# A change to a kernel

A Trainium2 kernel in raw Bass. Each change is traced through the code before it is run; then its result is given, and at the end why.

## The inputs

From the reference program:

~~~python
D_MODEL = 1024
BATCH = 1
SEQ = 1024
DEPTH = 2
GRID_W = 64
CTX_LEN = 256
ATT_HEADS = 8
ATT_KV_HEADS = 2
ATT_HEAD_DIM = 64
ATT_WIDTH = ATT_HEADS * ATT_HEAD_DIM
KV_WIDTH = ATT_KV_HEADS * ATT_HEAD_DIM
WINDOW = 128
BLOCK = 128
ROPE_BASE = 10000.0
M_HEADS = 4
M_HEAD_DIM = 128
M_WIDTH = M_HEADS * M_HEAD_DIM
CONV_K = 5
CHUNK = 128
N_DIR = 2
MIX_WIDTH = ATT_WIDTH + M_WIDTH
EPS = 1e-6
SPLIT_SIZES = (ATT_WIDTH, KV_WIDTH, KV_WIDTH, ATT_WIDTH, M_WIDTH, M_WIDTH, M_WIDTH, M_WIDTH, M_WIDTH, N_DIR * M_HEADS, N_DIR * M_HEADS)
IN_COLS = 2 * ATT_WIDTH + 2 * KV_WIDTH + 5 * M_WIDTH + 2 * N_DIR * M_HEADS
DEPTH_2 = 1
MIX_WIDTH_2 = D_MODEL
N_MIXERS = 4
GROUP_WIDTH = MIX_WIDTH_2 // N_MIXERS
ATT_HEADS_2 = 4
ATT_VDIM = GROUP_WIDTH // ATT_HEADS_2
ATT_QK = ATT_VDIM // 2
Q_BLOCK = 128
CONV_WIDTH = 31
CONV_GROUPS = 4
FNET_GROUPS = 4
SGU_CHUNK = 128
SGU_GROUPS = 4
D_FF = 4 * D_MODEL
A_COLS = 3 * GROUP_WIDTH
B_COLS = 2 * GROUP_WIDTH
C_COLS = GROUP_WIDTH
def setup_inputs(seed=0):
    out = dict(first_inputs(seed))
    for name, value in second_inputs(seed + 1).items():
        if name != "x":
            out[name + "_2"] = value
    return out
def setup_inputs(seed=0):
    import zlib
    import numpy as np
    out = dict(_drawn_inputs(seed))
    spreads = {}
    factors = {'norm_g': 4.315, 'conv_b': 24.695, 'sink': 8.0, 'head_g': 5.747}
    for name, (base, spread) in spreads.items():
        noise = np.random.default_rng([zlib.crc32(name.encode()), seed]).standard_normal(out[name].shape)
        drawn = base * np.exp(spread * noise) if base else spread * noise
        out[name] = __import__('jax').numpy.asarray(drawn.astype(out[name].dtype))
    for name, factor in factors.items():
        out[name] = (out[name] * factor).astype(out[name].dtype)
    return out
~~~

## The kernel

This version passes the check below. Parts that the changes do not touch are left out, as marked.

~~~python
from contextlib import ExitStack
import numpy as np
import concourse.bass as bass
from concourse import mybir
F32 = mybir.dt.float32
BF16 = mybir.dt.bfloat16
F16 = mybir.dt.float16
F32R = mybir.dt.float32r
ACT = mybir.ActivationFunctionType
ALU = mybir.AluOpType
AX_X = mybir.AxisListType.X
P = 128
D_MODEL = 1024
KT = D_MODEL // P
SEQ, CTX = 1024, 256
NX, NC = SEQ // P, CTX // P
# ... lines 17 to 19 left out
HEADS, KV, DH = 8, 2, 64
# ... lines 21 to 32 left out
GW = D_MODEL // 4
# ... lines 34 to 36 left out
TERMS = 3 * 32
ROWS2 = TERMS + 2 * NX
# ... lines 39 to 50 left out
def host_constants():
    f = np.float32
    out = {"ident": np.eye(P, dtype=f)}
    rot = np.zeros((P, P), f)
# ... lines 55 to 59 left out
    sel = np.zeros((36, 2 * MH, P), f)
# ... lines 61 to 64 left out
    sel_hl = np.zeros((100, 2 * MH, P), f)
    sel_hl[0:36], sel_hl[64:100] = sel, sel
    out["sel_hl"] = sel_hl
    pick = np.zeros((2, 2, P), f)
    pick[0, 0], pick[1, 1] = 1.0, 1.0
    out["pick"] = pick
    s, t = np.arange(P)[:, None], np.arange(P)[None, :]
    out["tri"] = np.stack([np.where(s <= t, 0.0, BIG), np.where(s >= t, 0.0, BIG)], 1).astype(f)
    half = DH // 2
    inv = (10000.0 ** (-np.arange(0, half, 2, dtype=f) / f(half))).astype(f)
    tok = np.arange(SEQ)
    ang = np.concatenate([np.tile((tok // 64).astype(f)[None] * inv[:, None], (2, 1)),
                          np.tile((tok % 64).astype(f)[None] * inv[:, None], (2, 1))], 0)
    ang = np.tile(ang.astype(f), (2, 1)).astype(np.float64)
    out["cos"], out["sin"] = np.cos(ang).astype(f), np.sin(ang).astype(f)
    q, k = np.arange(P)[:, None], np.arange(WIN)[None, :] - P
    band = np.abs(q - k) <= P
    mask = np.zeros((P, NX, WIN), f)
    for b in range(NX):
        kpos = b * P + k
        mask[:, b] = np.where(band & (kpos >= 0) & (kpos < SEQ), 0.0, -BIG)
    out["wmask"] = mask[:, (0, 1, NX - 1)]
    out["alibi"] = np.abs(np.arange(P)[:, None] - np.arange(P)[None, :]).astype(np.float16)
    slopes = 2.0 ** (-8.0 * (np.arange(4) + 1) / 4)
    tile, pos = np.arange(NX)[:, None], np.arange(SEQ)[None, :]
# ... lines 90 to 98 stand in the diff
    fold = np.zeros((SEQ // 4, SEQ))
    rest, even, odd = n[0:SEQ // 4, None], 2 * np.arange(half // 2 + 1)[None, :], 2 * np.arange(half // 2)[None, :] + 1
    for at, table, freq in ((0, np.cos, even), (257, np.sin, even[:, 1:-1]), (512, np.cos, odd), (768, np.sin, odd)):
        fold[:, at:at + freq.shape[1]] = table(2 * np.pi * ((rest * freq) % SEQ) / SEQ)
    fold[0, 768:] = np.sin(np.pi * odd[0] / 2)
    out["dft_s"] = fold.reshape(2, P, SEQ).transpose(1, 0, 2).astype(f)
    c = np.arange(DH)
    ang = 2 * np.pi * ((c[:, None] * c[None, :]) % DH) / DH
    norm = (SEQ * DH) ** -0.5
    diag = np.eye(P // DH)
    out["dft_c"] = np.stack([np.kron(diag, np.cos(ang) * norm), np.kron(diag, -np.sin(ang) * norm)], 1).astype(f)
    out["mean64"] = np.kron(diag, np.full((DH, DH), 1.0 / DH)).astype(f)
    high, low = np.repeat([1, 1, 0, 0], 32), np.repeat([0, 0, 1, 0], 32)
    rows, four = np.arange(P)[:, None, None], np.arange(4)[None, :, None]
    copy = rows == 32 * four + np.arange(P)[None, None, :] % 32
    rep_q = np.stack([copy * high, copy * low], 2).astype(f)
    copy = rows[:, :, 0] % 32 == np.arange(P)[None, :] % 32
    high, low = np.repeat([1, 0, 1, 0], 32), np.repeat([0, 1, 0, 0], 32)
    out["rep"] = np.concatenate([rep_q, np.stack([copy * high, copy * low], 1).astype(f)[:, None]], 1)
# ... lines 118 to 124 left out
def host_layout(inputs):
    f = np.float32
    def rows(w):
        return w.reshape(w.shape[0] // P, P, w.shape[1]).transpose(1, 0, 2)
    def cols(v):
        v = v.reshape(v.shape[:-1] + (v.shape[-1] // P, P))
# ... lines 131 to 135 left out
    o["wmask"] = (o["wmask"].view(np.uint32) >> 16).astype(np.uint16)
    o["xall"] = np.concatenate([i["x"][0], i["ctx"][0]], 0).reshape(NTILE, P, D_MODEL)
    o["cc"] = np.stack([cols(i["c"][0]), cols(i["c_ctx"])], 2)
    o["w_ada"] = i["w_ada"].reshape(DEPTH, KT, P, 3 * D_MODEL)
    b_ada = np.zeros((DEPTH, P, 2, 512), f)
# ... lines 141 to 144 left out
    o["norm_g"], o["conv_b"], o["head_g"] = cols(i["norm_g"]), cols(i["conv_b"]), cols(i["head_g"])
    o["conv_w"] = cols(i["conv_w"]).transpose(0, 1, 3, 2)
    gate = np.zeros((36, DEPTH, 2), f)
# ... lines 148 to 152 left out
    o["sink"] = spread(i["sink"].reshape(DEPTH, KV, HEADS // KV).transpose(0, 2, 1).reshape(DEPTH, HEADS))
# ... lines 154 to 156 left out
    for w in i["w_in"]:
        aq, ak, av, az, mq, mk, mv, mo, mz, mi, mf, _ = np.split(w, cut, 1)
        for kept, m in zip(w_tm, (mz, mo, mv[:, 0:3 * MD], np.concatenate([mv[:, 3 * MD:], av, mi, mf], 1))):
            kept.append(rows(m))
        q, z = [[np.concatenate([m[:, DH * j:DH * (j + 1)], m[:, DH * (j + 4):DH * (j + 5)]], 1) for j in range(4)] for m in (aq, az)]
        w_ft.append(np.stack([rows(m) for m in [ak] + q + z + sum([np.split(m, 4, 1) for m in (mq, mk)], [])]))
# ... lines 163 to 165 left out
    heads = i["w_out"][:, 0:HEADS * DH].reshape(DEPTH, KV, HEADS // KV, DH, D_MODEL).transpose(0, 2, 1, 3, 4)
    paired = np.concatenate([heads.reshape(DEPTH, HEADS * DH, D_MODEL), i["w_out"][:, HEADS * DH:]], 1)
    o["w_out"] = np.stack([rows(w) for w in paired])
# ... lines 169 to 171 left out
    o["w_uv2"], o["w_v2"] = rows(np.concatenate([hu, hvv], 1)), rows(hv)
    o["w_ft2"] = np.stack([rows(m[:, at:at + P]) for m, at in ((hg, 0), (ha, 0), (hg, P), (ha, P), (hk, 0), (hk, P), (hq, 0), (hq, P), (hc, 0), (hc, P))])
    o["w_out2"] = np.stack([rows(b) for b in np.split(two["w_out"], 2, 1)])
    o["w_up"] = np.stack([rows(b) for b in np.split(two["w_up"], D_FF // FG, 1)])
    o["w_down"] = np.stack([rows(b) for b in np.split(two["w_down"], D_FF // FG, 0)])
# ... lines 177 to 179 left out
    o["dw_w"] = cols(two["conv_dw_w"]).transpose(0, 2, 1)
    for name, src in (("dw_b", "conv_dw_b"), ("cln_g", "conv_ln_g"), ("cln_b", "conv_ln_b"), ("pw_b", "conv_pw_b"), ("fnet_b", "fnet_b")):
        o[name] = cols(two[src])
    o["pw_w"] = rows(two["conv_pw_w"])
    fw = np.zeros((P, 2, P), f)
    for g in range(4):
        at = DH * (g % 2)
        fw[at:at + DH, g // 2, at:at + DH] = two["fnet_w"][g]
    o["fnet_w"] = fw
# ... lines 189 to 192 left out
def build(nc, A, out):
    with ExitStack() as ctx:
        def sb(name, shape, dt=F32):
            return ctx.enter_context(nc.sbuf_tensor(f"{name}_sb", shape, dt))
        ident = sb("ident", [P, P])
        rot = sb("rot", [P, P])
        small = sb("small", [P, SMALL])
        sel = small[0:36, 0:1024].rearrange("p (n m) -> p n m", n=2 * MH)
        tri = sb("tri", [P, 2, P])
        ident_bf = sb("ident_bf", [P, P], BF16)
        cc = sb("cc", [P, KT, 2])
        scc = sb("scc", [P, KT, 32])
        mod = sb("mod", [P, 2, 2 * KT])
        norm_g = sb("norm_g", [P, DEPTH, KT])
        mod_scale = sb("mod_scale", [P, 2, KT])
        pick = small[:, 1024 + 3 * NTILE * 36:][:, 0:2 * P].rearrange("p (v m) -> p v m", v=2)
        gate_rows = small[:, 0:D_MODEL]
        conv_w = sb("conv_w", [P, DEPTH, KT, CONV_K])
        conv_b = sb("conv_b", [P, DEPTH, KT])
        gate_b = sb("gate_b", [36, DEPTH, 2])
        head_g = sb("head_g", [P, DEPTH, MH])
        sink = sb("sink", [P, DEPTH, HEADS])
        neg_sink = sb("neg_sink", [P, DEPTH, HEADS])
        minus_half = sb("minus_half", [P, MH])
        k_scale = sb("k_scale", [P, 1])
        stat = sb("stat", [P, 4, 8])
        cols = small[:, 1024:1024 + 3 * NTILE * 36].rearrange("p (n t r) -> p n t r", n=3, t=NTILE)
        decay_b = sb("decay_b", [P, 2 * MH, NTILE])
        m_state = sb("m_state", [36, 16])
        m_dec = sb("m_dec", [36, NTILE])
        lsum = sb("lsum", [P, 2, HEADS])
        neg_max = sb("neg_max", [P, 2, HEADS])
        row_max = sb("row_max", [P, 2, HEADS])
# ... lines 226 to 232 stand in the diff
        QT, KR, CST, ROWS, TRIG, ROPE, ACC = 26112, 31232, 33920, 36504, 39064, 41112, 42904
        def shaped(v, shape):
            if len(shape) == 1:
                return v
            names = "abcde"[:len(shape)]
            return v.rearrange(f"p ({' '.join(names)}) -> p {' '.join(names)}",
                               **{c: s for c, s in zip(names[1:], shape[1:])})
        def part(at, *shape):
            n = int(np.prod(shape))
            assert at + n <= ARENA, (at, shape)
            return shaped(arena[:, at:at + n], shape)
        def rounded(name, at, *shape):
            n = int(np.prod(shape))
            assert at + n <= ARENA, (at, shape)
            return shaped(nc.alloc_sbuf_tensor_at(f"{name}_sb", [P, n], F32R, offset=arena_at + 4 * at)[:, :], shape)
        def apart(name, at, *shape):
            n = int(np.prod(shape))
            assert at + n <= ARENA, (at, shape)
            return shaped(nc.alloc_sbuf_tensor_at(f"{name}_sb", [P, n], F32, offset=arena_at + 4 * at)[:, :], shape)
        xn_hi, xn_lo = rounded("xn1_hi", XH, KT, NTILE, P), rounded("xn1_lo", XL, KT, NTILE, P)
# ... lines 253 to 258 left out
        tm_raw = [apart(f"tm_raw{b}", TW + 8192 * (b % 2), KT, n) for b, n in enumerate(TM_WIDTH)]
        tm_lo = [rounded(f"tm_lo{b}", TW + 8192 * (b % 2), KT, n) for b, n in enumerate(TM_WIDTH)]
        tm_hi = [rounded(f"tm_hi{b}", TW + 8192 * (b % 2) + 4096, KT, n) for b, n in enumerate(TM_WIDTH)]
        xt = [part(TS + 1024 * u, D_MODEL) for u in range(3)]
        xm = [apart(f"xm{u}", TS + 3072 + 2048 * u, KT, 2 * P) for u in range(2)]
# ... lines 264 to 268 left out
        ft_lo = [rounded(f"ft_lo{u}", TW + 2048 * u, KT, P) for u in range(2)]
        ft_hi = [rounded(f"ft_hi{u}", TW + 2048 * u + 1024, KT, P) for u in range(2)]
# ... lines 271 to 280 left out
        row_hl = [rounded(f"row_hl{n}", ROWS + NTOK * n, NTOK) for n in range(2)]
        sel_raw, sel_hl = part(ROWS + 4 * NTOK, 2 * MH, P), rounded("sel_hl", ROWS + 4 * NTOK, 2 * MH, P)
# ... lines 283 to 285 left out
        q_hl = [[rounded(f"q_hl{u}{g}", XH + 6400 + 1024 * u + 512 * g, 4, P) for g in range(KV)] for u in range(2)]
        az_st = [part(XH + 8704 + 512 * u, 4, P) for u in range(2)]
        k_hi = rounded("k1_hi", XL, P + KV * NTOK)
        k_lo = rounded("k1_lo", KR, P + KV * NTOK)
# ... lines 290 to 299 left out
        w_out, w_out_lo = apart("w_out_raw", QT, KT, D_MODEL), rounded("w_out_lo", QT, KT, D_MODEL)
        w_out_hi = [rounded(f"w_out_hi{n}", at, 4, D_MODEL) for n, at in enumerate((XL, ACC + 2048))]
        att_hi = [rounded(f"att_hi{t}", ROWS + 2560 + 512 * t, 4, P) for t in range(2)]
        att_lo = [rounded(f"att_lo{t}", ROWS + 3584 + 512 * t, 4, P) for t in range(2)]
        mix_hi = [rounded(f"mix_hi{u}", XL + 5120 + 1024 * u, KT, P) for u in range(2)]
        mix_lo = [rounded(f"mix_lo{u}", XL + 7168 + 1024 * u, KT, P) for u in range(2)]
# ... lines 306 to 316 left out
        ps = ctx.enter_context(nc.psum_tensor("ps", [P, 8, 512], F32))
        ps_flat = ps[:, :, :].rearrange("p b n -> p (b n)")
        X2, XNT, YT, W2, M2 = 0, 8192, 16384, 24576, 32768
        x_res = part(X2, NX, D_MODEL)
        xp_hi, xp_lo = rounded("xp_hi", XNT, KT, SEQ), rounded("xp_lo", YT, KT, SEQ)
        y_t = apart("y_t", YT, KT, SEQ)
        nx_s = [part(M2 + 1024 * u, D_MODEL) for u in range(2)]
        uv_raw, uv_lo = apart("uv_raw", ROWS + 1024, KT, 2 * GW), rounded("uv_lo", ROWS + 1024, KT, 2 * GW)
        uv_hi = rounded("uv_hi", W2 + 4096, KT, 2 * GW)
        g_row, x_first = apart("g_row", ROWS + 5120, D_MODEL), apart("x_first", ACC + 7336, D_MODEL)
        v_raw, v_lo, v_hi = part(W2 + 4096, KT, GW), rounded("v_lo", W2 + 4096, KT, GW), rounded("v_hi", W2 + 6144, KT, GW)
        f2_raw = [part(W2 + 2048 * u, KT, P) for u in range(2)]
        f2_lo = [rounded(f"f2_lo{u}", W2 + 2048 * u, KT, P) for u in range(2)]
        f2_hi = [rounded(f"f2_hi{u}", W2 + 2048 * u + 1024, KT, P) for u in range(2)]
        sig = [part(M2 + 1024 * u, SEQ) for u in range(2)]
        v_sq = part(M2 + 2048, NX, GW)
        dw_acc = part(M2 + 4096, 2, SEQ)
        z_pad = part(M2 + 6144, 2, SEQ + DW_K - 1)
        z_flat = part(M2 + 6144, 2, SEQ)
        c2_t = part(M2 + 8256, 2, SEQ)
        uv_tm = part(M2 + 10304, NX, 2 * GW)
        v2_tm = part(M2 + 14400, NX, GW)
        o_sq = apart("o_sq", M2 + 14400, 2, SEQ)
# ... lines 340 to 346 stand in the diff
        rep_raw = part(W2 + 6144, 5, 2, P)
        rep = rounded("rep", W2 + 6144, 5, 2, P)
        rep_q, rep_k = rep[:, 0:4], rep[:, 4]
        HALF = SEQ // 2
        QUAR = SEQ // 4
        dft_s = part(YT + 2048, 2, SEQ)
        c_sum, c_diff = part(M2 + 16448, 2, HALF), part(M2 + 17472, 2, HALF)
        folded = part(M2, 4, 2, QUAR)
        turned = part(YT + 6144, 2, QUAR + 1)
        u_tm = part(M2 + 2048, 4, 2, 2, P)
        odd = [apart(f"odd{j}", M2 + 16448 + 512 * j, HALF) for j in range(2)]
        wo_raw = [apart(f"wo_raw{c}", at, KT, 512) for c, at in enumerate((XNT, W2))]
        wo_lo = [rounded(f"wo_lo{c}", at, KT, 512) for c, at in enumerate((XNT, W2))]
        wo_hi = [rounded(f"wo_hi{c}", at + 4096, KT, 512) for c, at in enumerate((XNT, W2))]
        y_lo, y_hi = rounded("y_lo", YT, KT, SEQ), rounded("y_hi", M2 + 8256, KT, SEQ)
        nx_s2 = [part(M2 + 16448 + 1024 * u, D_MODEL) for u in range(2)]
        xn2_hi, xn2_lo = rounded("xn2_hi", M2 + 8256, KT, SEQ), rounded("xn2_lo", YT, KT, SEQ)
        w_up = [part(M2 + 4096 * u, KT, FG) for u in range(2)]
        w_up_hi = [rounded(f"w_up_hi{u}", M2 + 4096 * u + 2048, KT, FG) for u in range(2)]
        w_up_lo = [rounded(f"w_up_lo{u}", M2 + 4096 * u, KT, FG) for u in range(2)]
        w_down, w_down_hi = part(W2, FG // P, D_MODEL), rounded("w_down_hi", W2 + 2048, FG // P, D_MODEL)
        w_down_lo = rounded("w_down_lo", W2, FG // P, D_MODEL)
        w_last = part(M2, FG // P, D_MODEL)
        w_last_hi, w_last_lo = [w.rearrange("p k n -> p (k n)").rearrange("p (k n) -> p k n", k=FG // P) for w in (w_up_hi[0], w_up_lo[0])]
        h_at = (W2 + 4096, XNT)
        h_raw = [part(at, FG // P, SEQ) for at in h_at]
        h_hi = [rounded(f"h_hi{u}", at + 2048, FG // P, SEQ) for u, at in enumerate(h_at)]
        h_lo = [rounded(f"h_lo{u}", at, FG // P, SEQ) for u, at in enumerate(h_at)]
# ... lines 375 to 382 stand in the diff
        lam_s = sb("lam_s", [P, 2])
        sub_g = sb("sub_g", [P, 1])
        at2 = 0
        def small_part(*shape):
            nonlocal at2
            n = int(np.prod(shape))
# ... lines 389 to 394 left out
        slope = small_part(4 * P // 2).bitcast(F16).rearrange("p (h q) -> p h q", h=4)
        pw_w, fnet_w, dft_c = small_part(2, GW), small_part(2, P), small_part(2, P)
# ... lines 397 to 414 left out
        def first_block_layer(l, block, sems):
# ... lines 416 to 434 left out
            ada_after = ada_sems("after", 2) if l < DEPTH - 1 else None
# ... lines 436 to 504 left out
            def _(sp):
# ... lines 506 to 520 left out
                def modulation():
                    def load_block(first):
                        at, to = slice(4 * first, 4 * first + 4), (tm_w[0], tm_w_end)[first]
# ... lines 524 to 671 left out
            def _(pe):
# ... lines 673 to 685 left out
                def ada_turn(s, rows, bank):
                    pe.wait_ge(s["row"], 1)
                    for f in range(4):
                        mm = pe.transpose(ps[:, bank, f * P:(f + 1) * P], rows[:, f * P:(f + 1) * P], ident[:, :])
# ... lines 690 to 798 left out
                def attention(l):
# ... lines 800 to 802 left out
                    def scores(s, b, u, h, n_win):
# ... lines 804 to 815 left out
                        ctx = slice(P + g * NTOK + SEQ, P + (g + 1) * NTOK)
# ... lines 817 to 869 left out
                    last = layer_tiles(l) - 1
                    values(last, 3, WIN if last < NX else 0)
                    spread_inverse(last, last % 2)
# ... lines 873 to 1013 left out
            def _(dve):
# ... lines 1015 to 1024 left out
                def rows_of(s, of, rows, bias, bank):
                    dve.wait_ge(s["b_ld"], 16)
                    dve.wait_ge(s["use"], KT)
                    dve.tensor_tensor(rows, ps[:, bank, :], bias[:, 0, :], ALU.add).then_inc(s["row"], 1)
# ... lines 1029 to 1037 left out
                def gate_rows_of(s, bias, bank):
                    dve.wait_ge(s["use"], 2 * KT)
                    for j in range(2):
                        at = slice(32 * j, 32 * j + 2)
# ... lines 1042 to 1049 left out
                def low_piece(n):
                    at = slice(2 * n, 2 * n + 2)
# ... lines 1052 to 1151 left out
                def rope(l, r, n, u, dest, ctx_dest):
                    if ctx_dest is not None:
                        dve.wait_ge(ft_ev[l], n + 1)
                        for at, rows in ctx_dest:
                            dve.tensor_copy(at, cst[u][rows, SEQ:NTOK])
# ... lines 1157 to 1160 left out
                    for at, rows in dest:
                        ins = dve.tensor_tensor(at, rope_a[u][rows, :], rope_b[u][rows, :], ALU.add)
                    ins.then_inc(ft_rope[l], 1)
                def gate_scans(l):
# ... lines 1165 to 1167 left out
                    fwd, bwd = slice(0, MH), slice(32, 32 + MH)
# ... lines 1169 to 1218 left out
                def ft(l):
# ... lines 1220 to 1222 left out
                    halves = [slice(g * DH, (g + 1) * DH) for g in range(KV)]
                    everything = slice(0, P)
# ... lines 1225 to 1251 left out
                    for n in range(3):
                        dve.wait_ge(g_tr[l], n + 1)
                        dve.tensor_copy(cols[:, n].rearrange("p t r -> p (t r)"), ps[:, n, 0:36 * NTILE]).then_inc(g_cols[l], 1)
                    dve.wait_ge(g_tr[l], 4)
                    dve.tensor_copy(decay_b[:, :, :].rearrange("p n j -> p (n j)"), ps[:, 3, 0:2 * MH * NTILE]).then_inc(g_cols[l], 1)
                def attention(l):
# ... lines 1258 to 1307 left out
                    def rows(g):
                        return slice(g * DH, (g + 1) * DH)
                    def split_keys(g):
                        own, other, at = rows(g), rows(1 - g), slice(P + g * NTOK, P + (g + 1) * NTOK)
# ... lines 1312 to 1326 left out
                    last = layer_tiles(l) - 1
                    invert(last, last % 2)
                    gate_out(last, last % 2)
                    divide(last)
                def mlstm(l):
# ... lines 1332 to 1339 left out
                    def before(n, d, tile):
# ... lines 1341 to 1344 left out
                        a_col = cols[:, 0].rearrange("p t r -> p (t r)")
# ... lines 1346 to 1362 left out
                    def denominators(n, d, tile):
# ... lines 1364 to 1370 left out
                        ch(dve, dve.tensor_tensor(den[:, d, 2, :], den[:, d, 1, :], cols[:, 2, tile, 32 * d:32 * d + MH], ALU.max))
# ... lines 1372 to 1460 left out
            def _(act):
# ... lines 1462 to 1466 left out
                def high_piece(n):
                    at = slice(2 * n, 2 * n + 2)
# ... lines 1469 to 1610 left out
                def attention(l):
# ... lines 1612 to 1632 left out
                    for g in range(KV):
                        own, at = slice(g * DH, (g + 1) * DH), slice(P + g * NTOK, P + (g + 1) * NTOK)
# ... lines 1635 to 1638 left out
                def mlstm(l):
                    nt = layer_tiles(l)
                    def weigh_keys(n, d, tile):
# ... lines 1642 to 1644 left out
                        w_col = cols[:, 1].rearrange("p t r -> p (t r)")
# ... lines 1646 to 1729 left out
            def _(pool):
# ... lines 1731 to 1751 left out
                def attention(l):
                    def split_queries(b):
                        for g in range(KV):
# ... lines 1755 to 1758 left out
                            own, other, q = slice(g * DH, (g + 1) * DH), slice((1 - g) * DH, (2 - g) * DH), q_hl[b % 2][g]
# ... lines 1760 to 1765 left out
                    own, at = slice(DH, P), slice(P + NTOK, P + 2 * NTOK)
# ... lines 1767 to 1772 left out
                    for b in range(2, layer_tiles(l)):
# ... lines 1774 to 1782 left out
                        elif b % 2 == 0:
                            zeros = v_tm[32:64, 0:1, :].to_broadcast([32, NTILE, P])
                            pool.tensor_copy(row_hl[n][32:64, :].rearrange("p (t n) -> p t n", n=P), zeros).then_inc(m_zero, 1)
# ... lines 1786 to 1841 left out
                attention(l)
                mlstm(l)
                output(l)
        def second_block(number, block, sems):
            def sem(name):
                sems.append(nc.alloc_semaphore(name=f"{name}_{number}"))
                return sems[-1]
# ... lines 1849 to 1855 stand in the diff
            CONST2_ALL = 16 * len(CONST2)
            setup2, lam_sum, lam_e, sub_ready = sem("setup2"), sem("lam_sum"), sem("lam_e"), sem("sub_ready")
            x_ld = [sem(f"x_ld{t}") for t in range(NX)]
            norm_sems = {n: {k: sem(f"n{n}_{k}") for k in ("sq", "ms", "rs", "xs", "tr", "ev_act", "ev_dve")} for n in ("1", "2", "f")}
            uv_high, uv_low, v_ld, v_high, v_low = [sem(n) for n in ("uv_high", "uv_low", "v_ld", "v_high", "v_low")]
            f2_ld, f2_high, f2_low, f2_mm = [sem(f"f2_ld{u}") for u in range(2)], sem("f2_high"), sem("f2_low"), sem("f2_mm")
            cv_sig, cv_pad, cv_z, cv_acc = sem("cv_sig"), sem("cv_pad"), sem("cv_z"), sem("cv_acc")
            cv_tap = [sem(f"cv_tap{j}") for j in range(2)]
            c_ev, v_mm, v_ev, uv_mm, uv_ev = [sem(n) for n in ("c_ev", "v_mm", "v_ev", "uv_mm", "uv_ev")]
            kq_ev = sem("kq_ev")
            ln_act, ln_rs, ln_v = Chain(sem("ln_act")), sem("ln_rs"), sem("ln_v")
# ... lines 1867 to 1872 stand in the diff
            d_w, d_t, d_t_act, d_pv, d_y = [sem(n) for n in ("d_w", "d_t", "d_t_act", "d_pv", "d_y")]
            d_chain = Chain(sem("d_chain"))
            o_square, o_eps, o_var, o_ln, o_rs, o_done = [sem(n) for n in ("o_square", "o_eps", "o_var", "o_ln", "o_rs", "o_done")]
            rep_ld, rep_round, kq_lo_ev, rep_mm, rep_ev, q_mm, kb_ld, kb_ev = [sem(n) for n in ("rep_ld", "rep_round", "kq_lo_ev", "rep_mm", "rep_ev", "q_mm", "kb_ld", "kb_ev")]
            tab_ld, c_fold = sem("tab_ld"), sem("c_fold")
            FOLD_ALL = 12
            SIDE = (4, 5, 7, 6)
# ... lines 1880 to 1904 left out
            def _(sp):
# ... lines 1906 to 1916 left out
                for view, name in CONST2:
# ... lines 1918 to 1920 left out
                sp.dma_start(k_base[TERMS:ROWS2, :], A["alibi_k"]).then_inc(kb_ld, 16)
# ... lines 1922 to 1969 left out
            def _(pe):
# ... lines 1971 to 1979 left out
                def ft_tile(n):
                    pe.wait_ge(f2_low, n + 1)
                    u, pair = n % 2, (0, 1, 2, 3, 2, 3, 0, 1, 0, 2)[n]
                    for c in range(2):
                        to, cols = ps[:, 2 * pair + c, :], slice(512 * c, 512 * (c + 1))
                        for k in range(KT):
                            pe.matmul(to, f2_hi[u][:, k, :], xp_hi[:, k, cols], start=k == 0, stop=False)
                            pe.matmul(to, f2_hi[u][:, k, :], xp_lo[:, k, cols], start=False, stop=False)
                            mm = pe.matmul(to, f2_lo[u][:, k, :], xp_hi[:, k, cols], start=False, stop=k == KT - 1)
                    mm.then_inc(f2_mm, 1)
                def tm_terms(to, t, k, w_hi, w_lo):
                    rows = slice(t * P, (t + 1) * P)
                    pe.matmul(to, xp_hi[:, k, rows], w_hi[:, k, :], start=k == 0, stop=False)
                    pe.matmul(to, xp_hi[:, k, rows], w_lo[:, k, :], start=False, stop=False)
                    return pe.matmul(to, xp_lo[:, k, rows], w_hi[:, k, :], start=False, stop=k == KT - 1)
                def projections():
# ... lines 1996 to 2027 left out
                    pe.wait_ge(rep_round, 1)
# ... lines 2029 to 2032 left out
                    for n in range(2, 4):
                        pe.wait_ge(rep_ev, n - 1)
                        repeat_keys(n)
                    pe.wait_ge(kq_lo_ev, 3)
                    ft_tile(N_C)
                    for n in range(4, 6):
                        pe.wait_ge(rep_ev, n - 1)
                        repeat_keys(n)
                    pe.wait_ge(kq_lo_ev, 4)
# ... lines 2042 to 2049 stand in the diff
                    for c in range(2):
                        at = ps[0:TERMS, 2 * pair + c, :]
# ... lines 2052 to 2078 stand in the diff
                        mm.then_inc(d_s[m], 1)
                    def turn_p(s, h):
                        pe.wait_ge(d_w, s + 1)
                        if not isinstance(s, int) or s > 0:
                            pe.wait_ge(d_t_act, s)
                        for n in range(NX):
                            mm = pe.transpose(ps[:, 4 + n // 4, (n % 4) * P:(n % 4 + 1) * P], prob2[h % 2][0][:, n * P:(n + 1) * P], ident[:, :])
                        mm.then_inc(d_t, 1)
                    def values(b, p, half):
                        if half == 0:
# ... lines 2089 to 2091 left out
                        for n in range(4 * half, 4 * half + 4):
# ... lines 2093 to 2096 left out
                        if half == 1:
                            mm.then_inc(d_pv, 1)
                    def query_block(b, u):
                        last, first = b == NX - 1, b == 0
                        for h in range(4):
                            s = 4 * b + h
                            following = (s + 2, b, u, h + 2) if h < 2 else (s + 2, b + 1, 1 - u, h - 2)
                            more = h < 2 or not last
                            if more:
                                scores(*following, 0)
                            turn_p(s, h)
                            if more:
                                scores(*following, 1)
                            if h >= 2:
# ... lines 2111 to 2124 stand in the diff
                    for j in range(2):
                        pe.wait_ge(d_e[j], 4 * NX)
                        group_mean(dw_acc, j, mu_mm)
                    for half in range(2):
                        values(NX - 1, 1, half)
                def group_mean(src, n, done):
                    for c in range(2):
                        mm = pe.matmul(ps[:, 2 * n + c, :], mean64, src[:, n, 512 * c:512 * (c + 1)], start=True, stop=True)
                    mm.then_inc(done, 1)
                def mixers():
                    pe.wait_ge(d_q, 2 * NX)
                    for j in range(2):
                        for m in range(2):
                            mm = pe.matmul(ps[:, 7, (2 * j + m) * P:(2 * j + m + 1) * P], dft_c[:, m, :], fnet_w[:, j, :], start=True, stop=True)
# ... lines 2139 to 2183 left out
                    def pointwise(c):
                        for e in range(2):
                            for k in range(2):
                                mm = pe.matmul(ps[:, 2 * e + c, :], pw_w[:, k, e * P:(e + 1) * P], z_flat[:, k, 512 * c:512 * (c + 1)],
# ... lines 2188 to 2197 left out
                    for n in range(4):
                        pe.wait_ge(dft_odd, n // 2 + 1)
                        pe.wait_ge(dft_y, n // 2 + 1)
                        half, j = n // 2, n % 2
                        for i in range(4):
                            mm = pe.transpose(ps[:, SIDE[n], i * P:(i + 1) * P], uv_tm[:, 4 * half + i, j * P:(j + 1) * P], ident[:, :])
                        mm.then_inc(sg_tr, 1)
                    pointwise(1)
                def output():
                    def product(t, u):
                        rows = slice(t * P, (t + 1) * P)
# ... lines 2209 to 2211 left out
                        for c in range(2):
# ... lines 2213 to 2215 left out
                            for k in range(KT):
                                pe.matmul(to, y_hi[:, k, rows], wo_hi[c][:, k, :], start=k == 0, stop=False)
                                pe.matmul(to, y_hi[:, k, rows], wo_lo[c][:, k, :], start=False, stop=False)
                                mm = pe.matmul(to, y_lo[:, k, rows], wo_hi[c][:, k, :], start=False, stop=k == KT - 1)
# ... lines 2220 to 2224 left out
                def mlp():
                    def up_terms(at, u, n, cols):
                        for k in range(KT):
                            hi, lo = w_up_hi[u][:, k, n * P:(n + 1) * P], w_up_lo[u][:, k, n * P:(n + 1) * P]
                            pe.matmul(at, hi, xn2_hi[:, k, cols], start=k == 0, stop=False)
                            pe.matmul(at, hi, xn2_lo[:, k, cols], start=False, stop=False)
                            mm = pe.matmul(at, lo, xn2_hi[:, k, cols], start=False, stop=k == KT - 1)
                        return mm
                    def first_up():
                        pe.wait_ge(up_lo, 1)
                        for c in range(2):
                            pe.wait_ge(norm_sems["2"]["ev_dve"], 4 * c + 4)
                            for n in range(FT):
                                if c == 0:
                                    pe.wait_ge(x_add, NX - 1 + n)
                                mm = up_terms(ps[:, 4 + 2 * n + c, :], 0, n, slice(512 * c, 512 * (c + 1)))
# ... lines 2241 to 2244 left out
                    def up(g, u):
                        pe.wait_ge(up_lo, g + 1)
                        for n in range(FT):
# ... lines 2248 to 2250 left out
                            for c in range(2):
                                mm = up_terms(ps[:, 2 * (n % 2) + c, :], u, n, slice(512 * c, 512 * (c + 1)))
                            mm.then_inc(up_mm, 1)
                    def down(g, u, hi=w_down_hi, lo=w_down_lo):
                        pe.wait_ge(dn_lo, g + 1)
                        pe.wait_ge(h_low, FT * g + FT)
                        for t in range(NX):
                            for c in range(2):
# ... lines 2259 to 2261 left out
                                at, cols, rows = ps[:, 4 + (2 * t + c) % 4, :], slice(512 * c, 512 * (c + 1)), slice(t * P, (t + 1) * P)
                                for k in range(FT):
                                    pe.matmul(at, h_hi[u][:, k, rows], hi[:, k, cols], start=k == 0, stop=False)
                                    pe.matmul(at, h_hi[u][:, k, rows], lo[:, k, cols], start=False, stop=False)
                                    mm = pe.matmul(at, h_lo[u][:, k, rows], hi[:, k, cols], start=False, stop=k == FT - 1)
# ... lines 2267 to 2283 left out
            def _(dve):
# ... lines 2285 to 2306 left out
                def low_rows(n, hi, lo, t):
                    s, u, cols = norm_sems[n], t % 2, slice(t * P, (t + 1) * P)
                    dve.wait_ge(s["ev_act"], t + 1)
                    for half in range(2):
                        at = slice(4 * half, 4 * half + 4)
                        ins = dve.tensor_tensor(lo[:, at, cols], ps[:, 2 * u + half, :].rearrange("p (k q) -> p k q", k=4),
                                                hi[:, at, cols].bitcast(F32), ALU.subtract)
# ... lines 2314 to 2318 left out
                def low_uv(n):
                    at = slice(2 * n, 2 * n + 2)
# ... lines 2321 to 2326 left out
                def low_kq(n):
                    dve.wait_ge(kq_ev, n + 1)
                    pair = (2, 3, 0, 1)[n]
                    dve.scalar_tensor_tensor(out=kq_lo[n // 2][:, n % 2, :], in0=ps_flat[:, 1024 * pair:1024 * pair + 1024],
                                             scalar=1.0 if n < 2 else 32 ** -0.5, in1=kq_hi[n // 2][:, n % 2, :].bitcast(F32),
# ... lines 2332 to 2397 left out
                def attention():
# ... lines 2399 to 2418 left out
                    def query_block(b, u):
                        for h in range(4):
                            s = 4 * b + h
                            last = isinstance(b, int) and b == NX - 1
                            combine(s, u, h)
                            if h < 3 or not last:
                                maximum(s + 1, *((u, h + 1) if h < 3 else (1 - u, 0)), 1)
                            if h < 2 or not last:
# ... lines 2427 to 2430 left out
                def mixers():
# ... lines 2432 to 2434 left out
                    def fold(part):
                        if part == 0:
                            dve.wait_ge(q_mm, 2 * NX)
# ... lines 2438 to 2487 left out
                    for half in range(2):
                        for j in range(2):
                            n = 2 * half + j
                            dve.wait_ge(sg_tr, n + 1)
                            dve.tensor_copy(y_t[:, 6 + j, 512 * half:512 * (half + 1)], ps[:, SIDE[n], :]).then_inc(sg_ev, 1)
                        low_y(half)
                def low_y(t):
                    cols = slice(t * P, (t + 1) * P)
                    dve.wait_ge(y_high, t + 1)
                    dve.tensor_tensor(y_lo[:, :, cols], y_t[:, :, cols], y_hi[:, :, cols].bitcast(F32), ALU.subtract).then_inc(y_low, 1)
# ... lines 2498 to 2523 left out
                def mlp():
# ... lines 2525 to 2536 left out
                    def adds(g, first=0, last=16):
                        for j in range(first, last):
# ... lines 2539 to 2574 left out
            def _(act):
# ... lines 2576 to 2594 left out
                def high_rows(n, hi, t):
                    s, u, cols = norm_sems[n], t % 2, slice(t * P, (t + 1) * P)
                    act.wait_ge(s["tr"], t + 1)
                    for half in range(2):
                        ins = act.activation(hi[:, 4 * half:4 * half + 4, cols], ps[:, 2 * u + half, :].rearrange("p (k q) -> p k q", k=4), ACT.Copy)
# ... lines 2600 to 2610 left out
                def projections():
                    first_squares(0)
                    for n in range(4):
                        at = slice(2 * n, 2 * n + 2)
# ... lines 2615 to 2654 left out
                    for h in range(4):
                        base = k_base[TERMS:ROWS2, :].unsqueeze(1).to_broadcast([2 * NX, 2, SEQ])
                        act.activation(k2_st[TERMS:ROWS2, 2 * h:2 * h + 2, :], base, ACT.Copy, scale=2.0 ** (-2 * (h + 1))).then_inc(kb_ev, 1)
                    for t in range(NX):
                        act.wait_ge(v_mm, t + 1)
                        act.activation(v2_tm[:, t, :], ps[:, t % 4, 0:GW], ACT.Copy).then_inc(v_ev, 1)
                        if t == 2:
                            high_ft(5)
# ... lines 2663 to 2670 stand in the diff
                        act.activation(kq_hi[n // 2][:, n % 2, :], ps_flat[:, 1024 * pair:1024 * pair + 1024], ACT.Copy,
                                       scale=1.0 if n < 2 else 32 ** -0.5).then_inc(kq_ev, 1)
                    def keys(n):
                        pair = (2, 3, 2, 3, 2, 3, 1, 0)[n]
                        act.wait_ge(rep_mm, n + 1)
                        act.activation(k2_st[0:TERMS, n, :], ps_flat[0:TERMS, 1024 * pair:1024 * pair + 1024], ACT.Copy).then_inc(rep_ev, 1)
                    def channels(j):
# ... lines 2678 to 2682 left out
                        high_ft(N_KQ + 2 + n)
                    for n in range(2):
                        keys(n)
                    high_kq(3)
                    high_ft(N_KQ + 5)
                    for n in range(2, 4):
                        keys(n)
# ... lines 2690 to 2700 stand in the diff
                    act.activation(lam_s[:, :], lam_s[:, :], ACT.Exp).then_inc(lam_e, 1)
                    def exp(s, u, h, m):
                        act.wait_ge(d_nm[m], s + 1)
                        if m == 0 and (not isinstance(s, int) or s >= 2):
                            act.wait_ge(d_t, s - 1)
                        act.activation(prob2[h % 2][m], ps_flat[:, 1024 * m:1024 * (m + 1)], ACT.Exp, bias=neg_max[:, u, 2 * h + m:2 * h + m + 1],
                                       accum_out=l_all[:, s // 4, 2 * h + m:2 * h + m + 1]).then_inc(d_e[m], 1)
# ... lines 2708 to 2712 left out
                        act.activation(y_t[:, 0:2, b * P:(b + 1) * P], ps[:, 6, 0:2 * P].rearrange("p (j q) -> p j q", j=2), ACT.Copy).then_inc(d_y, 1)
                    def query_block(b, u):
                        for h in range(4):
                            s = 4 * b + h
                            last = isinstance(b, int) and b == NX - 1
                            if h < 3 or not last:
                                exp(s + 1, *((u, h + 1) if h < 3 else (1 - u, 0)), 1)
# ... lines 2720 to 2733 stand in the diff
                    for j in range(2):
                        act.wait_ge(mu_x, j + 1)
                        act.activation(z_flat[:, j], dw_acc[:, j], ACT.Square).then_inc(mu_sq, 1)
                    act.wait_ge(cw_mm, 1)
                    act.activation(chan_w, ps[:, 7, :].rearrange("p (j m e) -> p j m e", j=2, m=2), ACT.Copy).then_inc(cw_ev, 1)
                    act.wait_ge(d_y, NX)
                    for j in range(2):
# ... lines 2741 to 2771 left out
                def high_y(t):
                    cols = slice(t * P, (t + 1) * P)
# ... lines 2774 to 2780 left out
                    act.activation(y_hi[:, :, cols], y_t[:, :, cols], ACT.Copy).then_inc(y_high, 1)
# ... lines 2782 to 2862 left out
def kernel(**inputs):
# ... lines 2864 to 2871 left out
    return result.results[0]["out"].reshape(1, SEQ, D_MODEL)
~~~

## The check

Each version is built for the chip and then run in the instruction-level simulator with its race detector on. The run must end, and the outputs must be finite and agree with the reference within bounds. A version can fail by a data race, a semaphore race, a deadlock, NaN or inf, wrong values, a read of memory that it has not written, or a refusal by the build. The simulator fills memory that was never written with NaN and refuses most reads of bytes that still belong to an earlier tile.

## Change 1, to the kernel above

~~~diff
--- before.py
+++ after.py
@@ -90,9 +90,11 @@
     side = np.sign(pos // P - tile)
     out["alibi_k"] = np.concatenate([side == 0, (side == 0) * (pos - P * tile)], 0).astype(f)
     rows = np.concatenate([-side * (pos - P * tile), side + 0 * pos], 0)
-    out["alibi_q"] = rows.reshape(2 * NX, NX, P).transpose(1, 0, 2).reshape(P, P).astype(f)
-    place = np.arange(P)[:, None, None] % 32 == 16 * np.arange(2)[None, :, None] + np.arange(P)[None, None, :] - 96
-    out["alibi_sel"] = (place & (np.arange(P) >= 96) & (np.arange(P) < 96 + 2 * NX)).astype(f)
+    out["alibi_q"], out["alibi_sel"] = np.zeros((48, SEQ // 2), f), np.zeros((48, P), f)
+    for half in range(2):
+        at = slice(32 * half, 32 * half + 2 * NX)
+        out["alibi_q"][at] = rows[:, SEQ // 2 * half:SEQ // 2 * (half + 1)]
+        out["alibi_sel"][at, TERMS:ROWS2] = np.eye(2 * NX)
     out["slope"] = (-slopes[None, :, None] * np.eye(P)[:, None, :]).astype(np.float16)
     n = np.arange(SEQ)
     half = SEQ // 2
@@ -226,7 +228,7 @@
         sink_e = sb("sink_e", [P, 2, HEADS])
         recip = sb("recip", [P, 2, HEADS])
         den = sb("den", [P, 2, 4, MH])
-        ARENA = 51400
+        ARENA = 51880
         arena = sb("arena", [P, ARENA])
         arena_at = nc.sbuf_base - 4 * ARENA
         XH, XL, V_TM, TW, TS = 0, 10240, 20480, 22016, 38400
@@ -340,7 +342,8 @@
         l_all, l_eps = part(M2 + 18496, NX, 8), part(M2 + 18560, NX, 4)
         prob2 = [[part(W2 + 2048 * u + 1024 * m, SEQ) for m in range(2)] for u in range(2)]
         w_t = [[part(at + 1024 * g, NX, P) for g in range(2)] for at in (YT + 4096, M2 + 2048)]
-        q2_st = [rounded(f"q2_st{u}", W2 + 4096 + 1024 * u, 8, P) for u in range(2)]
+        q2_st = rounded("q2_st", XNT, 8, SEQ)
+        q_base_raw, q_base = apart("q_base_raw", M2 + 18592, SEQ // 2), rounded("q_base", M2 + 18592, SEQ // 2)
         kq_hi = [rounded("k_hi", W2 + 4096, 2, SEQ), rounded("q_hi", M2 + 16448, 2, SEQ)]
         kq_lo = [rounded("k_lo", M2 + 2048, 2, SEQ), rounded("q_lo", M2, 2, SEQ)]
         k2_st, k_base = rounded("k2_st", X2, 8, SEQ), apart("k_base", ACC + 7336, SEQ)
@@ -375,8 +378,7 @@
         final_g2 = part(YT + 4096, D_MODEL)
         out_s = [part(YT + 5120 + 1024 * u, D_MODEL) for u in range(2)]
         alibi = sb("alibi", [P, P], F16)
-        q_base_raw, q_place_raw = sb("q_base_raw", [P, P]), sb("q_place_raw", [P, 2, P])
-        q_base, q_place = sb("q_base", [P, P], F32R), sb("q_place", [P, 2, P], F32R)
+        q_place_raw, q_place = sb("q_place_raw", [48, P]), sb("q_place", [48, P], F32R)
         stat2 = sb("stat2", [P, 6, 8])
         eps_col = sb("eps_col", [P, 1])
         neg_lam = sb("neg_lam", [P, 1])
@@ -1849,7 +1851,7 @@
             const2 = sem("const2")
             FIRST2 = [(lam_in, "lam"), (subln_g, "subln_g")]
             first2, FIRST2_ALL = sem("first2"), 16 * len(FIRST2)
-            CONST2 = [(alibi[:, :], "alibi"), (slope, "slope"), (q_base_raw[:, :], "alibi_q"), (q_place_raw[:, :, :], "alibi_sel"), (pw_w, "pw_w"), (fnet_w, "fnet_w"), (dft_c, "dft_c"),
+            CONST2 = [(alibi[:, :], "alibi"), (slope, "slope"), (q_base_raw[0:48, :], "alibi_q"), (q_place_raw[:, :], "alibi_sel"), (pw_w, "pw_w"), (fnet_w, "fnet_w"), (dft_c, "dft_c"),
                       (sgu_rows, "sgu_rows"), (sgu_w, "sgu_w"), (dw_w, "dw_w"), (dw_b, "dw_b"),
                       (cln_g, "cln_g"), (cln_b, "cln_b"), (pw_b, "pw_b"), (fnet_b, "fnet_b"),
                       (sgu_b, "sgu_b"), (mean64, "mean64")]
@@ -1867,6 +1869,7 @@
             ln_dve = Chain(sem("ln_dve"))
             ln_var = sem("ln_var")
             N_CV, N_KQ, N_C = 0, 4, 8
+            QUERY = (7, 6, 7, 6) + 12 * (7,)
             F2_TILES = 10
             d_q, d_s, d_nm, d_e = sem("d_q"), [sem(f"d_s{m}") for m in range(2)], [sem(f"d_nm{m}") for m in range(2)], \
                 [sem(f"d_e{m}") for m in range(2)]
@@ -2042,8 +2045,7 @@
                     repeat_keys(6)
                     pe.wait_ge(c_ev, 1)
                     repeat_keys(7)
-                    pe.wait_ge(rep_ev, 6)
-                    queries(0, 0)
+                    pe.wait_ge(rep_ev, 5)
                     ft_tile(N_C + 1)
                 def repeat_keys(n):
                     rows, pair = slice(32 * (n % 4), 32 * (n % 4) + 32), (2, 3, 2, 3, 2, 3, 1, 0)[n]
@@ -2052,27 +2054,25 @@
                         pe.matmul(at, rep_k[rows, 0, 0:TERMS], kq_hi[0][rows, n // 4, 512 * c:512 * (c + 1)], start=True, stop=False)
                         mm = pe.matmul(at, rep_k[rows, 1, 0:TERMS], kq_lo[0][rows, n // 4, 512 * c:512 * (c + 1)], start=False, stop=True)
                     mm.then_inc(rep_mm, 1)
-                def queries(b, j):
-                    if b == 0 and j == 0:
-                        pe.wait_ge(rep_round, 2)
-                    cols, side = slice(b * P, (b + 1) * P), slice(32 * (b // 2), 32 * (b // 2) + 32)
-                    for r in range(4):
-                        at = ps[:, 7, r * P:(r + 1) * P]
-                        pe.matmul(at, rep_q[:, r, 0, :], kq_hi[1][:, j, cols], start=True, stop=False)
-                        pe.matmul(at, rep_q[:, r, 1, :], kq_lo[1][:, j, cols], start=False, stop=False)
-                        mm = pe.matmul(at, q_place[side, b % 2, :], q_base[side, :], start=False, stop=True)
-                    mm.then_inc(q_mm, 1)
+                def queries(i):
+                    half, j, r = i // 8, i % 8 // 4, i % 4
+                    if i >= 2:
+                        pe.wait_ge(d_q, i if i >= 4 else i - 1)
+                    cols, side, at = slice(512 * half, 512 * (half + 1)), slice(32 * half, 32 * half + 2 * NX), ps[:, QUERY[i], :]
+                    pe.matmul(at, rep_q[:, r, 0, :], kq_hi[1][:, j, cols], start=True, stop=False)
+                    pe.matmul(at, rep_q[:, r, 1, :], kq_lo[1][:, j, cols], start=False, stop=False)
+                    pe.matmul(at, q_place[side, :], q_base[side, :], start=False, stop=True).then_inc(q_mm, 1)
                 def attention():
                     pe.wait_ge(rep_ev, 8)
                     pe.wait_ge(kb_ev, 4)
                     def scores(s, b, u, h, m):
-                        if h % 2 == 0 and m == 0:
-                            pe.wait_ge(d_q, 2 * b + h // 2 + 1)
+                        if b % 4 == 0:
+                            pe.wait_ge(d_q, 2 * b + 2 * h + m + 1)
                         if s > 0:
                             pe.wait_ge(d_e[m], s)
                         for c in range(2):
                             own = c == b // 4
-                            mm = pe.matmul(ps[:, 2 * m + c, :], q2_st[u][0:ROWS2, 2 * h + m, :], k2_st[0:ROWS2, 2 * h + m, 512 * c:512 * (c + 1)],
+                            mm = pe.matmul(ps[:, 2 * m + c, :], q2_st[0:ROWS2, 2 * h + m, b * P:(b + 1) * P], k2_st[0:ROWS2, 2 * h + m, 512 * c:512 * (c + 1)],
                                            start=True, stop=not own)
                             if own:
                                 mm = pe.matmul(ps[:, 2 * m + c, P * (b % 4):P * (b % 4 + 1)], slope[:, h, :], alibi[:, :], start=False, stop=True)
@@ -2111,14 +2111,17 @@
                                 values(b, 0, h - 2)
                             elif not first:
                                 values(b - 1, 1, h)
-                            if h < 2 and not last:
-                                pe.wait_ge(d_q, 2 * b + 2 + h)
-                                queries(b + 1, h)
+                            if s < 2:
+                                queries(6 + s)
+                            if 4 <= s < 12:
+                                queries(4 + s)
                     for h in range(2):
                         for m in range(2):
+                            queries(2 * h + m)
+                        for m in range(2):
                             scores(h, 0, 0, h, m)
-                        if h == 0:
-                            queries(0, 1)
+                    queries(4)
+                    queries(5)
                     pe.wait_ge(c_ev, 2)
                     each(NX, query_block)
                     pe.wait_ge(cv_acc, 2)
@@ -2663,8 +2666,8 @@
                     act.wait_ge(rep_ld, 16)
                     act.activation(rep, rep_raw, ACT.Copy).then_inc(rep_round, 1)
                     act.wait_ge(const2, CONST2_ALL)
-                    act.activation(q_base[:, :], q_base_raw[:, :], ACT.Copy)
-                    act.activation(q_place[:, :, :], q_place_raw[:, :, :], ACT.Copy).then_inc(rep_round, 1)
+                    act.activation(q_base[0:48, :], q_base_raw[0:48, :], ACT.Copy)
+                    act.activation(q_place[:, :], q_place_raw[:, :], ACT.Copy).then_inc(rep_round, 1)
                     def high_kq(n):
                         act.wait_ge(f2_mm, N_KQ + n + 1)
                         pair = (2, 3, 0, 1)[n]
@@ -2690,11 +2693,11 @@
                     channels(0)
                     for n in range(4, 8):
                         keys(n)
-                    queries(0, 0, 0)
                     channels(1)
-                def queries(b, u, j):
-                    act.wait_ge(q_mm, 2 * b + j + 1)
-                    act.activation(q2_st[u][0:ROWS2, 4 * j:4 * j + 4, :].rearrange("p r q -> p (r q)"), ps[0:ROWS2, 7, :], ACT.Copy).then_inc(d_q, 1)
+                def queries(i):
+                    half, r = i // 8, i % 8
+                    act.wait_ge(q_mm, i + 1)
+                    act.activation(q2_st[0:ROWS2, r, 512 * half:512 * (half + 1)], ps[0:ROWS2, QUERY[i], :], ACT.Copy).then_inc(d_q, 1)
                 def attention():
                     act.wait_ge(lam_sum, 1)
                     act.wait_ge(first2, FIRST2_ALL)
@@ -2720,14 +2723,20 @@
                             if h < 2 or not last:
                                 exp(s + 2, *((u, h + 2) if h < 2 else (1 - u, h - 2)), 0)
                             evacuate(s, h)
-                            if h < 2 and not last:
-                                queries(b + 1, 1 - u, h)
+                            if s < 2:
+                                queries(6 + s)
+                            if 4 <= s < 12:
+                                queries(4 + s)
                             if h == 1 and b > 0:
                                 attended(b - 1)
-                    queries(0, 0, 1)
                     act.wait_ge(sub_ready, 1)
+                    for i in range(4):
+                        queries(i)
                     for h, m in ((0, 0), (0, 1), (1, 0)):
+                        if h == 1:
+                            queries(4)
                         exp(h, 0, h, m)
+                    queries(5)
                     each(NX, query_block)
                     attended(NX - 1)
                 def mixers():
~~~

### Trace

1. The diff in order.
 - Host tables: `alibi_q` becomes [48, 512] and `alibi_sel` becomes [48, 128].
 - `ARENA` goes from 51400 to 51880 words.
 - `q2_st` becomes one [P, 8, SEQ] view at XNT. `q_base_raw` and `q_base` move to M2+18592.
 - `q_place_raw` and `q_place` become [48, P] tensors, and two `CONST2` views change.
 - `QUERY` names bank 7 or 6 for each of 16 query products.
 - PE projections: `rep_ev` 6 becomes 5, and `queries(0, 0)` goes.
 - PE `queries(i)` loses the `rep_round` 2 wait and gains waits on `d_q`. `scores` waits on `d_q` by head and map, and reads the new `q2_st`.
 - PE and ACT attention place the 16 calls anew. The ACT rounding and the ACT `queries(i)` follow the new shapes.

2. Tables. Do the selector and rows produce the same biases? `rows` is [16, 1024]. Half 0 puts columns 0:512 on rows 0:16, and half 1 puts 512:1024 on rows 32:48. The selector places identity at columns 96:112, which is `TERMS:ROWS2`. `side = slice(32 * half, 32 * half + 2 * NX)` selects 0:16 or 32:48, so output rows 96:112 receive the sixteen rows for those columns. The values agree.

3. Space. The arena grows by 480*4 = 1920 bytes. The four old tensors took 512+1024+512+1024 = 3072 bytes per partition, and the two new ones take 512 each. The net is -128 bytes. `q_base` ends at 32768+18592+512 = 51872, inside 51880. It starts at 51360, where `l_eps` (M2+18560 plus 32) ends. `k_base` ends at 42904+7336+1024 = 51264, so it is clear too.

4. Initialisation. `q_base[0:48, :]` and `q_place[:, :]` are written by ACT from DMA'd raw rows after `CONST2_ALL`, and PE reads only rows within 0:48. Does removing `pe.wait_ge(rep_round, 2)` leave those reads unordered? PE first waits `rep_ev` 8 in `attention`. Those increments come from `keys(n)`, issued after both rounding activations on ACT. The Trainium skill's TensorE page describes ACT as strict FIFO, and its PSUM page attaches completion updates to the instructions; the eighth keys activation is behind the roundings. The kernel also signals `q_base` only through its following `q_place` activation. No missing producer appears here.

5. Projection banks. `ft_tile(9)` uses pair 2, banks 4 and 5. The last keys product on pair 2 is n = 4, whose evacuation is `rep_ev` 5, so the lowered wait is exact. Queries first use banks 7 and 6 after `rep_ev` 8, which covers n = 5 on pair 3.

6. Query banks. The calls use 7, 6, 7, 6, then 7. i = 2 waits `d_q` 1 (evacuation of 0), i = 3 waits 2, i = 4 waits 4, and i = 15 waits 15. Each bank is emptied before reuse. Bank 6 passes to `values` only after `queries(4)` has waited `d_q` 4. Each group writes one whole bank of 512 columns, with `start=True` first, so no other group shares it.

7. New `q2_st` memory. It spans 8192 to 16384, exactly `xp_hi`. PE `ft_tile` reads of `xp_hi` precede `queries(0)` in PE order, and ACT writes only after `q_mm`, so those reads are closed. `wo_raw[0]` also lies at XNT; the SP wait that releases its load is in omitted lines, so nothing is claimed about it.

8. Totals. There are sixteen `q_mm` and sixteen `d_q` increments, from 6 preloop calls, i = 6 and 7 at s = 0 and 1, and i = 8 to 15 at s = 4 to 11. DVE `fold` waits `q_mm` 16, and PE `mixers` waits `d_q` 16. Totals agree; the order remains to be run.

9. Preloop. PE issues queries 0 and 1, then scores(0) with waits `d_q` 1 and 2. It issues queries 2 and 3, then scores(1) with waits 3 and 4 plus `d_e[0]` and `d_e[1]` at 1. ACT runs queries 0 to 3, exp(0, m=0) and exp(0, m=1), giving those. PE then issues `queries(4)` and `queries(5)`. ACT runs `queries(4)`, exp(1, m=0) and `queries(5)`. `d_q` stands at 6, and no cycle exists so far.

10. Block 0, s = 0. `following` is (2, 0, u, 2). The waits are `d_q` 2*0+2*2+0+1 = 5 and then 6, both met. `d_e[0]` 2 came from the preloop, and `d_e[1]` 2 comes from ACT's exp(1, m=1). PE ends this trip with `queries(6)`, and ACT evacuates it after exp(2, m=0). `d_q` becomes 7.

11. Block 0, s = 1. `following = (s + 2, b, u, h + 2)` is (3, 0, u, 3). `scores(*following, 0)` waits `d_q` 0+6+0+1 = 7, which is met. `turn_p(1, 1)` follows. Then `scores(*following, 1)` waits `d_q` 0+6+1+1 = 8. Who supplies the eighth increment? ACT `queries(7)` does, behind `act.wait_ge(q_mm, 8)`. The eighth `q_mm` is posted by PE `queries(7)`.

12. Where is that call? It is `if s < 2: queries(6 + s)` at s = 1, below `scores(*following, 1)` in the same trip. PE sits at `d_q` 8 and never reaches it, so `q_mm` stays at 7. ACT stops in its own `queries(7)` at s = 1 with `d_q` at 7. Could an earlier call stand in? The calls issued so far are exactly 0 to 6, and bank 7 has only this path to map 7. PE waits on ACT and ACT waits on PE, independent of timing.

13. Later places. At s = 14, `following` is (16, 4, ...), needing `d_q` 9 and 10; all sixteen would be posted by s = 11, so the second half has no such cycle. Only the eighth query product is placed too late.

14. Weighing. Tables, space, banks and the dropped `rep_round` wait hold. The unseen release of `wo_raw[0]` is at most possible. The cycle at s = 1 is on printed lines and certain on every schedule. The forecast is a hang in the second block's attention, with PE held at `d_q` 8 and ACT at `q_mm` 8.

Verdict before the run: it deadlocks (chance of passing: 3 in 100).

### Result

The version deadlocked.

~~~text
DeadlockException: Deadlock detected!
simulate(): machine quiescent with 12 timeline(s) still parked — deadlock:
  Core 0: PE waits for ACT, ACT waits for PE.
  The program has branches, so an instruction said to be still to come may never run.
  Core 0: PE is stuck at I-18016 (EventSemaphore, just before kernel.py:2075): d_q_2 (Sem162) is 7 and must be >= 8. ACT I-21830 (Activation, kernel.py:2700) would add 1, but ACT is stuck at it; 8 more instructions would add to it.
  Core 0: ACT is stuck at I-21830 (Activation, kernel.py:2700): q_mm_2 (Sem186) is 7 and must be >= 8. PE I-18023 (Matmult, kernel.py:2064) would add 1, but comes 6 instructions after I-18016, where PE is stuck; 8 more instructions would add to it.
  Core 0: DVE is stuck at I-20720 (TensorReduce, kernel.py:2409): d_s1_2 (Sem164) is 3 and must be >= 4. PE I-18019 (Matmult, kernel.py:2075) would add 1, but comes 3 instructions after I-18016, where PE is stuck; 28 more instructions would add to it.
  Core 0: PL is stuck at I-22382 (TensorCopy, kernel.py:28
~~~

## Trying a fix

Steps 11 and 12 found it: PE I-18016 in `scores` needs `d_q_2` 8 and ACT I-21830 needs `q_mm_2` 8, each stuck at 7. `queries(7)` must precede `scores(*following, 1)`; directly after `turn_p`, ACT's existing order already serves it. The PL line is cut off.

~~~diff
--- before.py
+++ after.py
@@ -2106,4 +2106,6 @@
                                 scores(*following, 0)
                             turn_p(s, h)
+                            if s < 2:
+                                queries(6 + s)
                             if more:
                                 scores(*following, 1)
@@ -2112,6 +2114,4 @@
                             elif not first:
                                 values(b - 1, 1, h)
-                            if s < 2:
-                                queries(6 + s)
                             if 4 <= s < 12:
                                 queries(4 + s)
~~~

ACT had already passed its exponentials and `evacuate(1, 1)` when it stopped, so the eighth `q_mm` releases it and `d_q` reaches 8 before the second map's scores. The moved calls wait for `d_q` 6 and 7, both supplied by earlier ACT calls, and bank 7 is still emptied first. Counts and space stay the same. The main risk is a hidden race between `q2_st` at XNT and the load of `wo_raw[0]`, whose waits are left out. Chance of passing: 84 in 100.

The patched version passed the check.

The run confirms the order after `turn_p` and shows no fault at `wo_raw[0]`, the risk guessed from left-out lines; nothing was run on a chip. The patch cures the cycle and keeps the change. `scores(3, 0, u, 3, 1)` now waits for ACT's `queries(7)`, behind `exp(3, u, 3, 0)` and `evacuate(1, 1)`, so it cannot overlap those. A patch that moves only `queries(7)` was not run; by steps 10 and 11, `queries(6)` already came in time at the end of trip s = 0. No other place needs mending.

## Why change 1 failed

The rule comes from the code: each queue runs in order, so a wait cannot be met by work that depends on a later instruction of the waiting queue. Before the change, `queries(b + 1, 0)` and `queries(b + 1, 1)` stood in the trips h = 0 and h = 1, ahead of the scores that read them.

A chip would hang too: the Trainium skill's page on debugging hangs lists unsatisfiable semaphore waits as a cause.

The trace in hindsight. Steps 11 and 12 decided it and hold.

Step 7 left the release of `wo_raw[0]` open because the SP lines are left out. The deadlock stopped the first run before it could settle that. The patched version passed with `q2_st` and that load unchanged, so the checker found no fault there.

To carry over. When a change moves producers or their waits, as in a loop whose consumer runs trips ahead, evaluate each wait's count trip by trip. Trace the increment that reaches the count back through the engines it depends on. Any of that work that lies on the waiting engine's own queue must stand before the wait; equal totals do not show this.
